# A change to a kernel

A Trainium2 kernel in Tile. Each change is traced through the code before it is run; then its result is given, and at the end why.

## The inputs

From the reference program:

~~~python
D_MODEL = 1024
BATCH = 1
SEQ = 256
DEPTH = 1
CONV_DIM = D_MODEL
CONV_KERNEL = 31
SSM_EXPAND = 2
SSM_DIM = SSM_EXPAND * D_MODEL
SSM_HEAD_DIM = 64
SSM_HEADS = SSM_DIM // SSM_HEAD_DIM
SSM_GROUPS = 4
SSM_STATE = 128
SSM_CONV = 4
SSM_CHUNK = 128
SSM_BC = 2 * SSM_GROUPS * SSM_STATE
FFN_DIM = 2816
FFN_CONV = 3
DN_ALPHA = (2 * DEPTH) ** 0.25
DN_BETA = (8 * DEPTH) ** -0.25
LN_EPS = 1e-5
RMS_EPS = 1e-5
IN_SIZES = (2 * CONV_DIM, SSM_DIM, SSM_DIM + SSM_BC, SSM_HEADS, D_MODEL, D_MODEL)
IN_DIM = sum(IN_SIZES)
MOBA_HEADS = 8
MOBA_HEAD_DIM = 64
MOBA_BLOCK = 256
MOBA_TOPK = 3
MOBA_Q_CHUNK = 64
DIFF_HEADS = 4
DIFF_HEAD_DIM = 64
ATTN_Q_BLOCK = 128
ROPE_THETA = 10000.0
N_GROUPS = 4
EXPERTS_PER_GROUP = 8
N_EXPERTS = N_GROUPS * EXPERTS_PER_GROUP
EXPERT_TOPK = 2
D_EXPERT = 512
NORM_EPS = 1e-6
NEG_INF = -1e30
MOBA_WIDTH = MOBA_HEADS * MOBA_HEAD_DIM
DIFF_QK_WIDTH = DIFF_HEADS * 2 * DIFF_HEAD_DIM
DIFF_V_WIDTH = DIFF_HEADS * 2 * DIFF_HEAD_DIM
def setup_inputs(seed=0):
    out = dict(first_inputs(seed))
    for name, value in second_inputs(seed + 1).items():
        if name != "x":
            out[name + "_2"] = value
    return out
def setup_inputs(seed=0):
    import zlib
    import numpy as np
    out = dict(_drawn_inputs(seed))
    spreads = {}
    factors = {'conv_dw_b': 6.866,
     'conv_ln_g': 5.606,
     'conv_ln_b': 8.0,
     'ssm_conv_b': 8.0,
     'ssm_d': 8.0,
     'ssm_norm_w': 3.841,
     'ffn_dw_b': 6.535,
     'b_ada_2': 2.769,
     'norm1_g_2': 8.0,
     'lambda_q1_2': 6.506,
     'lambda_k1_2': 5.391,
     'lambda_k2_2': 5.193,
     'diff_subln_g_2': 8.0,
     'norm2_g_2': 4.307,
     'b_group_2': 6.414,
     'b_expert_2': 8.0,
     'final_g_2': 2.947}
    for name, (base, spread) in spreads.items():
        noise = np.random.default_rng([zlib.crc32(name.encode()), seed]).standard_normal(out[name].shape)
        drawn = base * np.exp(spread * noise) if base else spread * noise
        out[name] = jnp.asarray(drawn.astype(out[name].dtype))
    for name, factor in factors.items():
        out[name] = (out[name] * factor).astype(out[name].dtype)
    return out
~~~

## The kernel

This version passes the check below. Parts that the changes do not touch are left out, as marked.

~~~python
import math
from contextlib import ExitStack
import numpy as np
import concourse.bass as bass
import concourse.tile as tile
from concourse import mybir
from concourse._compat import with_exitstack
from concourse.masks import make_identity
F32 = mybir.dt.float32
F32R = mybir.dt.float32r
BF16 = mybir.dt.bfloat16
U32 = mybir.dt.uint32
I32 = mybir.dt.int32
AF = mybir.ActivationFunctionType
ALU = mybir.AluOpType
AX = mybir.AxisListType
PSUM = bass.MemoryType.PSUM
P = 128
T = 256
D = 1024
KD = 8
NH = 32
NE = 32
CAP = 64
UNIT = 2048
HALF = 1024
HL = 4
RING, RINGX, RINGA, RINGC, RINGB = 5, 5, 3, 4, 5
FFN = 2816
CK = 31
LN_EPS = 1e-5
RMS_EPS = 1e-5
NORM_EPS = 1e-6
ALPHA = 2.0 ** 0.25
LAM_INIT = 0.8 - 0.6 * math.exp(-0.3 * 0)
NEG = -1e30
def _units():
    u = []
    def chan(name, src, col, n, kt=8):
        step = min(n, UNIT // kt)
        for j in range(n // step):
            u.append((f"{name}{j}", src, 0, kt, col + step * j, step))
    def tok(name, src, col, kt):
        for k in range(0, kt, 4):
            u.append((f"{name}_{k // 4}", src, k, min(4, kt - k), col, 512))
    for j in range(4):
        chan(f"glu{j}a", "w_in", 256 * j, 256)
        chan(f"glu{j}g", "w_in", 1024 + 256 * j, 256)
    xb = 4096
    for g in range(4):
        u.append((f"bc{g}", "w_in", 0, 8, (xb + 2048 + 128 * g, xb + 2560 + 128 * g), 256))
        chan(f"xs{g}", "w_in", xb + 512 * g, 512)
        tok(f"z{g}", "w_in", 2048 + 512 * g, 8)
    chan("ga", "w_in", 7200, 1024)
# ... lines 55 to 64 left out
    for n in range(2):
        tok(f"dn{n}", "w_ffn_down", 512 * n, 22)
    for i, s in enumerate(("qm", "km", "vm", "qd", "kd", "vd")):
        tok(s, "w_in_2", 512 * i, 8)
    chan("gm", "w_in_2", 3072, 1024)
    chan("gd", "w_in_2", 4096, 1024)
    chan("pm", "w_proj_moba_2", 0, 1024, 4)
    chan("pd", "w_proj_diff_2", 0, 1024, 4)
    for n in range(2):
        tok(f"wu{n}", "w_out_2", 512 * n, 8)
    return u
UNITS = _units()
OFFSET = {}
# ... lines 78 to 81 left out
PP = [
# ... lines 83 to 87 left out
PPO = {}
for _l in (PP, PP2):
    _o = 0
    for _n, _w in _l:
        PPO[_n] = (_l is PP2, _o)
        _o += _w
NPP, NPP2 = (sum(w for _, w in l) for l in (PP, PP2))
RS = [
# ... lines 96 to 98 left out
RSO = {}
# ... lines 100 to 103 left out
NRS = _o
ROWS = ["ln_in_g", "ln_in_b", "ln1_g", "ln1_b", "ln2_g", "ln2_b", "final_g_2"]
def _unit(w, k0, kt, c, n):
    w = w[k0 * P:(k0 + kt) * P]
    w = np.concatenate([w[:, s:s + n // 2] for s in c], axis=1) if isinstance(c, tuple) else w[:, c:c + n]
    return w.reshape(kt, P, n).transpose(1, 0, 2).reshape(-1)
def layout(inp):
    a = {k: np.asarray(v) for k, v in inp.items()}
    sq = {k: (v[0] if k not in ("ln_in_g", "ln_in_b", "final_g_2") else v) for k, v in a.items()}
    out = {"x": sq["x"]}
    out["stream"] = np.concatenate([_unit(sq[s], k0, kt, c, n) for _, s, k0, kt, c, n in UNITS])
    w = sq["w_in"][:, 7168:7200]
    out["w_dt"] = np.ascontiguousarray(w.reshape(8, P, 32).transpose(1, 0, 2))
    r = np.concatenate([sq["w_group_2"], sq["w_expert_2"]], axis=1)
    out["w_route"] = np.ascontiguousarray(r.reshape(8, P, 36).transpose(1, 0, 2))
    ex = np.empty((NE, 3, 2, P, UNIT), np.float32)
    for i, n in enumerate(("w_gate_2", "w_up_2")):
        ex[:, i] = sq[n].reshape(NE, 2, 4, P, 512).transpose(0, 1, 3, 2, 4).reshape(NE, 2, P, UNIT)
    ex[:, 2] = sq["w_down_2"].reshape(NE, 4, P, 2, 512).transpose(0, 3, 2, 1, 4).reshape(NE, 2, P, UNIT)
    out["experts"] = ex.reshape(-1)
    for key, group in (("pp", PP), ("pp2", PP2)):
        cols = []
        for n, width in group:
            v = sq[n]
            if n in ("conv_dw_w", "ssm_conv_w", "ffn_dw_w"):
                v = v.reshape(v.shape[0], -1, P).transpose(2, 1, 0).reshape(P, width)
            else:
                v = v.reshape(width, P).T
            cols.append(v)
        out[key] = np.ascontiguousarray(np.concatenate(cols, axis=1))
    out["rs"] = np.concatenate([sq[n].reshape(-1) for n, _ in RS])[None]
    out["rows"] = np.stack([sq[n].reshape(-1) for n in ROWS])
    inv = (1.0 / (np.float32(10000.0) ** (np.arange(0, 64, 2, dtype=np.float32) / np.float32(64)))).astype(np.float32)
    ang = np.arange(T, dtype=np.float32)[:, None] * inv[None, :]
    c, s = np.cos(ang).astype(np.float32), np.sin(ang).astype(np.float32)
    out["rope"] = np.concatenate([c, c, -s, s], axis=1)
    return out
class Act:
    def __init__(self, f=None, h=None, l=None):
        self.f, self.h, self.l = f, h, l
class Halves:
    def __init__(self, *parts):
        self.parts = parts
    def __getitem__(self, i):
        p, k, *r = i
        return self.parts[k // 4][(p, k % 4, *r)]
@with_exitstack
def block_kernel(ctx, tc, I, out, modes):
    nc = tc.nc
    V, S, G, PE = nc.vector, nc.scalar, nc.gpsimd, nc.tensor
    const = ctx.enter_context(tc.tile_pool(name="const", bufs=1, reuse_waits="tile"))
    ring = ctx.enter_context(tc.tile_pool(name="ring", bufs=RING, reuse_waits="tile"))
    tmp = ctx.enter_context(tc.tile_pool(name="tmp", bufs=2, reuse_waits="tile"))
    mm = ctx.enter_context(tc.tile_pool(name="mm", bufs=4, space=PSUM))
    sm = ctx.enter_context(tc.tile_pool(name="sm", bufs=2, space=PSUM))
    ss = ctx.enter_context(tc.tile_pool(name="ss", bufs=2, space=PSUM))
    ehl = ctx.enter_context(ExitStack())
    hl = ehl.enter_context(tc.tile_pool(name="hl", bufs=HL, reuse_waits="tile"))
    dense = ctx.enter_context(ExitStack())
    dcon = dense.enter_context(tc.tile_pool(name="dcon", bufs=1, reuse_waits="tile"))
    def bank(pool, name):
        return pool.tile([P, 512], F32, tag="b", name=name)
    def stream(name):
        if name in ready:
            return ready[name][0], name
        off, kt, n = OFFSET[name]
        w = ring.tile([P, UNIT], F32, tag="w", name=f"w_{name}")
        src = I["stream"][off:off + P * kt * n].rearrange("(p m) -> p m", p=P)
        nc.sync.dma_start(w[:, :kt * n], src)
        return w[:, :kt * n].rearrange("p (k n) -> p k n", k=kt), name
    pp = dcon.tile([P, NPP], F32, name="pp")
    rs = dcon.tile([P, NRS], F32, name="rs")
    pp2 = const.tile([P, NPP2], F32, name="pp2")
    res = const.tile([P, 2, D], F32, name="res")
    ident = const.tile([P, P], F32, name="ident")
    make_identity(nc, ident)
    neghalf = const.tile([P, 16], F32, name="neghalf")
    V.memset(neghalf, -0.5)
    def par(name, i=0, n=1):
        second, o = PPO[name]
        return (pp2 if second else pp)[:, o + i:o + i + n]
    def row(name, pool):
        r = pool.tile([P, D], F32, tag="row", name=f"r_{name}", bufs=2)
        i = ROWS.index(name)
        nc.sync.dma_start(r, I["rows"][i:i + 1, :].to_broadcast([P, D]))
        return r
    def rsqrt(out, in_, scale, eps):
        n = out.free_size()
        first = V.tensor_scalar(out, in_, scale, eps, op0=ALU.mult, op1=ALU.add).ins
        e = neghalf[:, :n]
        if len(out.shape) == 3:
            e = e.rearrange("p (a b) -> p a b", a=out.shape[1])
        G.tensor_tensor(out, out, e, op=ALU.pow)
        return first
    def mode_of(name):
        return modes.get(name, 3)
    sg_pool = dense.enter_context(tc.tile_pool(name="sg", bufs=2, reuse_waits="tile"))
    ada_pool = sg_pool
    def split(h, l, f):
        a = S.activation(h, f, AF.Copy)
        return a.ins, V.tensor_tensor(l, f, h.bitcast(F32), op=ALU.subtract).ins
    def split_act(a, kt, step=4):
        for k in range(0, kt, step):
            s = slice(k, min(kt, k + step))
            split(a.h[:, s], a.l[:, s], a.f[:, s])
    def act(pool, kt, name, tags=("ah", "al"), f=None):
        return Act(f, *(pool.tile([P, kt, T], F32R, tag=t, name=f"{name}_{t}") for t in tags))
    def passes(w, name):
# ... lines 212 to 223 left out
        for i, (ks, cs) in enumerate(cuts):
            h, l = (hl.tile([P, HALF], F32R, tag=t, name=f"{t}_{name}_{i}")[:, :len(ks) * len(cs)]
# ... lines 226 to 229 left out
    def order(cuts, c0, n):
        return [(k, part, w[:, k - ks[0], c0 - cs[0]:c0 - cs[0] + n]) for ks, cs, ps_ in cuts if c0 in cs
                for some in (ps_[:2], ps_[2:]) for k in ks for part, w in some]
    def keep_warm(n, pool, name):
        b = bank(pool, f"warm_{name}")
        for _ in range(n):
            PE.matmul(b[:, :P], ident, ident, start=True, stop=True)
    ready = {}
    def prepare(name):
        w, _ = stream(name)
        ready[name] = (w, passes(w, name))
# ... lines 241 to 257 left out
        def part(u, t, kt, ps_):
            m = order(ps_, 0, 512)
            for j, (k, p_, wp) in enumerate(m):
                PE.matmul(banks[t], getattr(x, p_)[:, u + k, t * P:(t + 1) * P], wp,
                          start=(u == 0 and j == 0), stop=(u + kt == ktot and j == len(m) - 1))
# ... lines 263 to 273 left out
    def units(name, n):
        return [f"{name}{j}" for j in range(n)]
    def to_chan(src, evac, name, kt=8):
        for k in range(0, kt, 2):
            b = bank(sm, f"tr_{name}_{k}").rearrange("p (c t) -> p c t", c=2)
            for c in range(2):
                for t in range(2):
                    PE.transpose(b[:, c, t * P:(t + 1) * P], src(t, k + c), ident)
            evac(k, b)
    def affine_split(a, scale, bias, name):
        def evac(k, ps_):
            f = a.f[:, k:k + 2] if a.f is not None else sg_pool.tile([P, 2, T], F32, tag="sg", name=f"f_{name}{k}")
            for c in range(2):
                if k % 4:
                    a.last = V.tensor_scalar(f[:, c, :], ps_[:, c, :], scale(k + c), bias(k + c), op0=ALU.mult, op1=ALU.add).ins
                else:
                    a.act = S.activation(f[:, c, :], ps_[:, c, :], AF.Identity, scale=scale(k + c), bias=bias(k + c)).ins
            if a.f is None:
                a.act, a.last = split(a.h[:, k:k + 2], a.l[:, k:k + 2], f)
        return evac
    rstd = []
    def mean_rstd(x, name, eps=LN_EPS):
        st = tmp.tile([P, 2, 6], F32, tag="bnst", name=f"st_{name}")
        for h in range(2):
            V.bn_stats(st[:, h, :], x[:, h * 512:(h + 1) * 512])
        mv = tmp.tile([P, 2], F32, tag="mv", name=f"mv_{name}")
        V.bn_aggr(mv, st)
        r = tmp.tile([P, 1], F32, tag="rst", name=f"rs_{name}", bufs=4)
        rstd.append(rsqrt(r, mv[:, 1:2], 1.0, eps))
        return mv[:, 0:1], r
    def norm_rows(xn, src, t, name, kind, eps=LN_EPS):
        x = src[:, t, :]
        if kind == "ln":
            mean, r = mean_rstd(x, f"{name}{t}", eps)
            if t == 0 and name in ("in", "ln1"):
                nm = tmp.tile([P, 1], F32, tag="nm", name=f"nm_{name}{t}")
# ... lines 310 to 312 left out
        r = tmp.tile([P, 1], F32, tag="rst", name=f"rs_{name}{t}", bufs=4)
        s2 = tmp.tile([P, 1], F32, tag="s2", name=f"s2_{name}{t}")
# ... lines 315 to 319 left out
    def affine_rows(dst, src, g, b, eng):
        for t in range(2):
            eng.tensor_tensor(dst[:, t, :], src[:, t, :], g, op=ALU.mult)
            eng.tensor_tensor(dst[:, t, :], dst[:, t, :], b, op=ALU.add)
    def chan4(x, t, k, name):
        b = bank(sm, f"tr_{name}_{t}{k}").rearrange("p (c t) -> p c t", c=4)
        for c in range(4):
            last = PE.transpose(b[:, c, :], x[:, t, (k + c) * P:(k + c + 1) * P], ident).ins
        return b, last
    def to_chan_split(x, a, scale, bias, name, banks, after):
        for t in range(2):
            tok = slice(t * P, (t + 1) * P)
# ... lines 332 to 341 left out
    def scale_bias(dst, src, scale, bias):
        S.activation(dst, src, AF.Identity, scale=scale, bias=bias)
    cpad = dcon.tile([P, 8, 32], F32, name="cpad")
    V.memset(cpad, 0.0)
    silu_c = const.tile([P, 8], F32, name="silu_c")
    lam = const.tile([P, 4], F32, name="lam")
    mod = const.tile([P, 48], F32, name="mod")
    def load_ada(n, w):
        for i, v in enumerate(w):
            off = OFFSET[f"ada{n}_{i}"][0]
            nc.sync.dma_start(v, I["stream"][off:off + P * UNIT].rearrange("(p m) -> p m", p=P))
            ready[f"ada{n}_{i}"] = (v.rearrange("p (k n) -> p k n", k=4), None)
    pending = []
    def step(n=1):
        for _ in range(n):
            pending.pop(0)()
    def total(n, a):
        b = bank(sm, f"sum_ada{n}")
        for c in range(4):
            PE.matmul(b[:, c:c + 1], a[:, c * P:(c + 1) * P], ones[:, 0:1], start=True, stop=True)
        V.tensor_tensor(mod[:, 4 * n:4 * n + 4], b[:, :4], par("b_ada_2", 4 * n, 4), op=ALU.add)
    def ada(n, pool=mm):
        ps_ = bank(pool, f"ps_ada{n}")
        for i in range(2):
            w, _ = stream(f"ada{n}_{i}")
            for q in range(4):
                PE.matmul(ps_[32 * q:32 * q + 32, :], cpad[:, 4 * i + q, :], w[:, q, :], start=(i == 0), stop=(i == 1))
        got = []
        def evac():
            got.append(ada_pool.tile([P, 512], F32, tag="ada", name=f"sb_ada{n}", bufs=1))
            S.activation(got[0], ps_, AF.Copy)
        pending.append(evac)
        pending.append(lambda: total(n, got[0]))
    def ada_v(n):
        a = ada_pool.tile([P, 512], F32, tag="adv", name=f"sb_ada{n}", bufs=1)
        for i in range(2):
            w, _ = stream(f"ada{n}_{i}")
            for q in range(4):
                c = silu_c[:, 4 * i + q:4 * i + q + 1]
                if i + q:
                    V.scalar_tensor_tensor(a, w[:, q, :], c, a, op0=ALU.mult, op1=ALU.add)
                else:
                    V.tensor_scalar(a, w[:, q, :], c, None, op0=ALU.mult)
        return lambda: total(n, a)
    def mod_rows(col, pool, name):
        got = []
        for h in range(2):
            b = bank(pool, f"mr_{name}{h}")
            for c in range(4):
                PE.matmul(b[:, c * P:(c + 1) * P], col[:, 4 * h + c:4 * h + c + 1].to_broadcast([P, P]), ident,
                          start=True, stop=True)
            got.append(b)
        return got
    fetched, rings = [], {"ring": ring}
    slots_ = ["ringx"] * RINGX + ["ringa"] * RINGA + ["ringc"] * RINGC + ["ring"] * RING + ["ringb"] * RINGB
    def prefetch(n):
        while n > 0 and len(fetched) < 6 * NE:
            n -= 1
            c = len(fetched)
            e, i = 2 * (c // 12) + c % 2, (c % 12) // 2
            which = slots_.pop(next(j for j, r in enumerate(slots_) if c < 6 * NE - 12 or r != "ring"))
            slots_.append(which)
            w = rings[which].tile([P, UNIT], F32, tag="w", name=f"we_{e}_{i}")
            off = (6 * e + i) * P * UNIT
            src = I["experts"][off:off + P * UNIT].rearrange("(p m) -> p m", p=P)
            step_ = UNIT // 4 if e == NE - 1 and i > 2 else UNIT
            for j in range(0, UNIT, step_):
                nc.sync.dma_start(w[:, j:j + step_], src[:, j:j + step_])
            fetched.append(w.rearrange("p (k n) -> p k n", k=4))
    erw = ctx.enter_context(ExitStack())
    with ExitStack() as e1:
        b1 = e1.enter_context(tc.tile_pool(name="b1", bufs=1, reuse_waits="tile"))
        hT = act(b1, 8, "hT")
        vpad = b1.tile([P, 8, T + CK - 1], F32, tag="vpad", name="vpad")
        cacc = b1.tile([P, 8, T], F32, tag="cacc", name="cacc")
        ynT = Act(b1.tile([P, 16, T], F32, tag="ynT", name="ynT"))
        gate = {n: b1.tile([P, 8, T], F32, name=f"gate_{n}") for n in ("ga", "gb")}
        acs = b1.tile([P, T], BF16, name="acs")
        nacs = b1.tile([P, 2, 32], F32, name="nacs")
        dt = b1.tile([P, 2, 32], F32, name="dt")
        a_ = b1.tile([P, 2, 32], F32, name="a_")
        dec = b1.tile([P, 2, 32], F32, name="dec")
        with tc.tile_pool(name="pre", bufs=1, reuse_waits="tile") as pre:
            w_dt = pre.tile([P, 8, 32], F32, name="w_dt")
            x_sb = pre.tile([P, 2, D], F32, name="x_sb")
# ... lines 427 to 429 left out
            xn0 = pre.tile([P, 2, D], F32, name="xn0")
            hT.f = pre.tile([P, 8, T], F32, name="hTf")
# ... lines 432 to 438 left out
            with tc.issue_after(hT.last), tc.issue_after(hT.act):
                ident_b = dcon.tile([P, P], BF16, name="ident_b")
                V.tensor_copy(ident_b, ident)
                ones = dcon.tile([P, P], F32, name="ones")
                V.memset(ones, 1.0)
                upper = dcon.tile([P, P], F32, name="upper")
                G.affine_select(out=upper, in_=ones, pattern=[[1, P]], compare_op=ALU.is_ge, fill=0.0, base=0, channel_multiplier=-1)
                strict = dcon.tile([P, P], F32, name="strict")
                G.affine_select(out=strict, in_=ones, pattern=[[-1, P]], compare_op=ALU.is_gt, fill=0.0, base=0, channel_multiplier=1)
                before_b = const.tile([P, P], BF16, name="before_b")
                V.tensor_tensor(before_b, upper, ident, op=ALU.subtract)
                pick = dcon.tile([P, 32], BF16, name="pick")
                V.tensor_tensor(pick, ident[:, 0:32], ident[:, 32:64], op=ALU.add)
                V.tensor_tensor(pick, pick, ident[:, 64:96], op=ALU.add)
                ones_b = const.tile([P, P], BF16, name="ones_b")
                V.memset(ones_b, 1.0)
                strict_b = dcon.tile([P, P], BF16, name="strict_b")
                V.tensor_scalar(strict_b, strict, NEG, None, op0=ALU.mult)
                slots = const.tile([P, CAP], F32, name="slots")
# ... lines 458 to 462 left out
            for j in range(4):
                pa, pg = gemm_chan([f"glu{j}a0", f"glu{j}g0"], hT)
                sg = sg_pool.tile([P, 2, T], F32, tag="sg", name=f"sg{j}")
# ... lines 466 to 472 left out
            wd = [pre.tile([P, 8, 32], F32R, name=f"w_dt_{i}") for i in "hl"]
# ... lines 474 to 478 left out
            dtT = pre.tile([32, T], F32, name="dtT")
# ... lines 480 to 483 left out
            def s32(name):
                return pre.tile([P, 2, 32], F32, name=name)
# ... lines 486 to 500 left out
            lt = pre.tile([P, 64], F32, name="lt")
# ... lines 502 to 509 left out
            ah = pre.tile([P, 32], F32, name="ah")
# ... lines 511 to 513 left out
            a3 = pre.tile([P, 2, 3, 32], F32, name="a3")
# ... lines 515 to 518 left out
            rest = pre.tile([P, T], F32, name="rest")
# ... lines 520 to 527 left out
        def tap(i, k):
            o = cacc[:, i, :]
            if k == 0:
                V.tensor_scalar(o, vpad[:, i, 0:T], par("conv_dw_w", i * CK), par("conv_dw_b", i), op0=ALU.mult, op1=ALU.add)
            else:
                V.scalar_tensor_tensor(o, vpad[:, i, k:k + T], par("conv_dw_w", i * CK + k), o, op0=ALU.mult, op1=ALU.add)
        def conv4(dst, ps_, c):
            S.activation(dst, ps_, AF.Identity, scale=par("ssm_conv_w", 4 * c + 3), bias=par("ssm_conv_b", c))
            for s in range(1, 4):
                V.scalar_tensor_tensor(dst[:, s:], ps_[:, :T - s], par("ssm_conv_w", 4 * c + 3 - s), dst[:, s:],
                                       op0=ALU.mult, op1=ALU.add)
        ssd = {}
        with tc.tile_pool(name="grp", bufs=1, reuse_waits="tile") as grp:
            def ssd_in(g):
                (pbc,) = gemm_chan([f"bc{g}"], hT)
                bcT = grp.tile([P, 2, T], F32, tag="bcT", name=f"bcT{g}", bufs=2)
# ... lines 544 to 546 left out
                xsT = grp.tile([P, 4, T], F32, tag="xsT", name=f"xsT{g}")
# ... lines 548 to 551 left out
                zs = grp.tile([P, 2, 512], F32, tag="zs", name=f"zs{g}", bufs=2)
# ... lines 553 to 555 left out
            def ssd_core(g):
                bcT, xsT, zs = ssd.pop(g)
                h8 = slice(8 * g, 8 * g + 8)
                xh = grp.tile([P, 2, 512], F32, tag="xh", name=f"xh{g}")
                xd = grp.tile([P, 2, 512], F32, tag="xd", name=f"xd{g}")
# ... lines 561 to 572 left out
                b0 = grp.tile([P, P], F32, tag="b0", name=f"b0{g}")
                S.activation(b0, pb[:, :P], AF.Copy)
                xw = grp.tile([P, 512], F32, tag="xw", name=f"xw{g}")
# ... lines 576 to 579 left out
                st = grp.tile([P, 512], F32, tag="st", name=f"st{g}")
                S.activation(st, pst, AF.Copy)
                yg = grp.tile([P, 2, 512], F32, tag="yg", name=f"yg{g}")
                for c in range(2):
# ... lines 584 to 586 left out
                    cb = grp.tile([P, P], F32, tag="cb", name=f"cb{g}{c}", bufs=2)
                    S.activation(cb, pcb[:, :P], AF.Copy)
                    ems = []
                    for q in range(2):
                        psg = bank(ss, f"sg{g}{c}{q}").rearrange("p (h l) -> p h l", h=4)
                        em = grp.tile([P, 4, P], F32, tag="em", name=f"em{g}{c}{q}", bufs=2)
# ... lines 593 to 607 left out
                    yo = grp.tile([P, 512], F32, tag="xw", name=f"yo{g}{c}")
# ... lines 609 to 615 left out
                    s2 = grp.tile([P, 1], F32, tag="gs2", name=f"gs2{g}{c}", bufs=2)
                    S.activation(yo, y, AF.Square, accum_out=s2)
                    r = grp.tile([P, 1], F32, tag="gr", name=f"gr{g}{c}", bufs=2)
                    rsqrt(r, s2, 1.0 / 512, RMS_EPS)
                    S.activation(y, y, AF.Copy, scale=r)
                def evac(k, ps_):
                    for i in range(2):
                        S.activation(ynT.f[:, 4 * g + k + i, :], ps_[:, i, :], AF.Copy, scale=par("ssm_norm_w", 4 * g + k + i))
# ... lines 624 to 640 left out
        rw = erw.enter_context(tc.tile_pool(name="rw", bufs=1, reuse_waits="tile", side="right"))
        late = e1.enter_context(tc.tile_pool(name="late", bufs=1, reuse_waits="tile"))
        ynT.h, ynT.l = (late.tile([P, 16, T], F32R, tag=f"ynT_{i}", name=f"ynT_{i}") for i in "hl")
        split_act(ynT, 16)
        def ssm_out(j):
            (ps_,) = gemm_chan([f"ws{2 * j}", f"ws{2 * j + 1}"], ynT)
            gt = gate["gb"][:, 2 * j:2 * j + 2, :]
            V.scalar_tensor_tensor(gt, gt, 1.0, ps_, op0=ALU.add, op1=ALU.mult)
# ... lines 649 to 654 left out
        def pair_sums(x, name):
            s_ = sg_pool.tile([P, 2, T], F32, tag="sg", name=f"pair_{name}")
            V.tensor_tensor(s_, x[:, 0:2, :], x[:, 2:4, :], op=ALU.add)
            for i in (4, 6):
                V.tensor_tensor(s_, s_, x[:, i:i + 2, :], op=ALU.add)
            return s_
# ... lines 661 to 675 left out
        crs = late.tile([P, 2], F32, name="crs")
# ... lines 677 to 689 left out
        for n, i in ((4, "h"), (5, "l")):
            w = late.tile([P, 2, UNIT], F32, tag=f"ynT_{i}", name=f"w_ada{n}")
            load_ada(n, (w[:, 0], w[:, 1]))
        rg, rb = row("ln1_g", rw), row("ln1_b", rw)
        mixhl = b1.tile([P, 16, T], F32R, tag="ynT", name="mixhl")
# ... lines 695 to 710 left out
    with ExitStack() as e2:
        b2 = e2.enter_context(tc.tile_pool(name="b2", bufs=1, reuse_waits="tile"))
        xn1 = b2.tile([P, 2, D], F32, tag="xn1", name="xn1")
        first, last = (norm_rows(xn1, res, t, "ln1", "ln", 4 * LN_EPS) for t in range(2))
# ... lines 715 to 721 left out
        w_ada = [b2.tile([P, UNIT], F32, name=f"w_ada{i}") for i in range(3)]
        class Last:
            def __getitem__(self, i):
                return cv[0][i[0], i[1] - 20, i[2]]
        guT.f = Last()
        for j in range(11):
# ... lines 728 to 731 left out
            if j == 2:
# ... lines 733 to 736 left out
                load_ada(7, (w_ada[2], b2.tile([P, UNIT], F32, tag="xn1", name="w_ada3")))
            cv = []
            for b, ps_ in enumerate(banks):
                o = b2.tile([P, 2, T], F32, tag=f"cv{b}", name=f"cv{b}_{j}", bufs=2)
# ... lines 741 to 750 left out
        load_ada(8, [b2.tile([P, UNIT], F32, tag=i, name=f"w_ada8{i}") for i in ("ah", "al")])
# ... lines 752 to 760 left out
        xr = ring.tile([P, UNIT], F32, tag="w", name="xr").rearrange("p (t c) -> p t c", t=2)
# ... lines 762 to 774 left out
    with ExitStack() as e3:
        dense.close()
        b3o = e3.enter_context(tc.tile_pool(name="b3o", bufs=1, reuse_waits="tile"))
        sg_pool = e3.enter_context(tc.tile_pool(name="sg2", bufs=2, reuse_waits="tile"))
        ec = e3.enter_context(ExitStack())
        dcon = ec.enter_context(tc.tile_pool(name="dcon2", bufs=1, reuse_waits="tile"))
        ada_pool = dcon
        ident_b = dcon.tile([P, P], BF16, name="ident_b2")
        ones = dcon.tile([P, P], F32, name="ones2")
        mask_b = dcon.tile([P, P], BF16, name="mask_b")
        rs = dcon.tile([P, 36], F32, name="rs2")
        w_rt = dcon.tile([P, 8, 36], F32, name="w_rt")
        rope = dcon.tile([P, 2, 128], F32, name="rope")
        eo = e3.enter_context(ExitStack())
        b3 = eo.enter_context(tc.tile_pool(name="b3", bufs=1, reuse_waits="tile"))
        eu = eo.enter_context(ExitStack())
        b3u = eu.enter_context(tc.tile_pool(name="b3u", bufs=1, reuse_waits="tile"))
        uT = act(b3u, 8, "uT", f=b3.tile([P, 8, T], F32, tag="gate_gm", name="uTf"))
        nc.sync.dma_start(rope, I["rope"].rearrange("(t p) c -> p t c", p=P))
        ob = RSO["b_group_2"]
# ... lines 795 to 803 left out
        rings["ringx"] = ctx.enter_context(tc.tile_pool(name="ringx", bufs=RINGX, reuse_waits="tile", side="right"))
        gate2 = {n: b3.tile([P, 8, T], F32, tag=f"gate_{n}", name=f"gate_{n}") for n in ("gm", "gd")}
        att = eu.enter_context(tc.tile_pool(name="att", bufs=1, reuse_waits="tile"))
        erot = eu.enter_context(ExitStack())
        rot = erot.enter_context(tc.tile_pool(name="rot", bufs=1, reuse_waits="tile"))
        def rotated(name):
            o = (b3o if name in ("qm", "km", "kd") else att).tile([P, 4, T], F32, tag=name, name=f"{name}T")
            for t, ps_ in enumerate(gemm_tok(name, uT, 8, early=2 * (name == "qm"))):
                p4 = ps_.rearrange("p (h s d) -> p h s d", h=8, s=2)
                ab2 = rot.tile([P, 2, 512], F32, tag=f"r{t}", name=f"r{t}_{name}")
# ... lines 814 to 826 left out
        def values(name):
            o = (b3o if name == "vm" else att).tile([P, 2, 512], F32, tag=name, name=f"{name}V")
            for t, ps_ in enumerate(gemm_tok(name, uT, 8)):
                S.activation(o[:, t, :], ps_, AF.Copy)
            return o
        def softmax_parts(qT, kT, i, name):
# ... lines 833 to 840 left out
            for h in range(2):
                mx = sof.tile([P, 2], F32, tag="mx", name=f"mx_{name}{i}{h}", bufs=4)
# ... lines 843 to 845 left out
                pr = sof.tile([P, 384], F32, tag="pr", name=f"pr_{name}{i}{h}", bufs=4)
                sm_ = sof.tile([P, 2], F32, tag="sums", name=f"su_{name}{i}{h}", bufs=4)
# ... lines 848 to 852 left out
        def transposed(pr, name):
            tb = bank(sm, f"pt_{name}")
            for i in range(3):
                PE.transpose(tb[:, i * P:(i + 1) * P], pr[:, i * P:(i + 1) * P], ident)
            o = sof.tile([P, 384], F32, tag="pT", name=f"pT_{name}", bufs=3)
            V.tensor_copy(o, tb[:, :384])
            return o
        halves = (slice(0, P), slice(P, 384))
        def gates(n):
            for j in range(4):
                (ps_,) = gemm_chan([f"{n}{j}"], uT)
                S.activation(gate2[n][:, 2 * j:2 * j + 2, :], ps_, AF.Tanh, scale=0.5)
                if n == "gm":
                    prefetch(1)
# ... lines 867 to 884 left out
        sof = eu.enter_context(tc.tile_pool(name="sof", bufs=1, reuse_waits="tile"))
# ... lines 886 to 902 left out
        ds = att.tile([P, 2, 4], F32, name="ds")
        gsub = att.tile([P, 1], F32, name="gsub")
        V.tensor_scalar(gsub, par("diff_subln_g_2"), 1.0 - LAM_INIT, None, op0=ALU.mult)
        for i in range(4):
# ... lines 907 to 919 left out
            for t in range(2):
                sq = sg_pool.tile([P, 2, T], F32, tag="sg", name=f"sq{i}{t}")
# ... lines 922 to 924 left out
        def evac3(k, ps_):
            h = odT.h[:, k:k + 2, :]
            S.activation(h, ps_, AF.Copy, scale=gsub)
            V.scalar_tensor_tensor(odT.l[:, k:k + 2, :], ps_, gsub, h.bitcast(F32), op0=ALU.mult, op1=ALU.subtract)
# ... lines 929 to 935 left out
        moe = ctx.enter_context(tc.tile_pool(name="moe", bufs=1, reuse_waits="tile", side="right"))
        rings["ringa"] = ctx.enter_context(tc.tile_pool(name="ringa", bufs=RINGA, reuse_waits="tile", side="right"))
        def osb(name):
            return moe.tile([P, 2, 512], F32, tag="osb", name=name)
        g1 = osb("g1")
        g2 = moe.tile([P, 2, 512], F32, name="g2")
        for h, b in enumerate(mod_rows(mod[:, 16:24], sm, "g1")):
            S.activation(g1[:, h], b, AF.Copy)
        s2 = moe.tile([P, 8], F32, name="s2")
        V.tensor_scalar(s2, mod[:, 32:40], 1.0, None, op0=ALU.add)
        V.tensor_tensor(s2, s2, par("norm2_g_2", 0, 8), op=ALU.mult)
        rq = moe.tile([P, 2, 2], F32, name="rq")
        wr = moe.tile([P, 8, 36], F32, name="wr")
# ... lines 949 to 952 left out
        lgb = moe.tile([P, 36], F32, name="lgb")
        V.tensor_tensor(lgb, shw[:, :36], rs, op=ALU.add)
        prefetch(RINGA)
        mgT = Act(None, *(Halves(*(b3o.tile([P, 4, T], F32R, tag=t, name=f"mgT_{t}") for t in tags))
# ... lines 957 to 966 left out
        rings["ringc"] = ctx.enter_context(tc.tile_pool(name="ringc", bufs=RINGC, reuse_waits="tile", side="right"))
        for n in range(2):
            hh = slice(n * 512, (n + 1) * 512)
            for t, ps_ in enumerate(gemm_tok(f"wu{n}", mgT, 8, early=n)):
                g = sg_pool.tile([P, 512], F32, tag="sg", name=f"wug{n}{t}")
# ... lines 972 to 976 left out
    moe2 = ctx.enter_context(tc.tile_pool(name="moe2", bufs=1, reuse_waits="tile"))
    rings["ringb"] = ctx.enter_context(tc.tile_pool(name="ringb", bufs=RINGB, reuse_waits="tile"))
    prefetch(RING + RINGB)
    def small(name, shape, dt=F32):
        return moe2.tile([P, *shape], dt, name=name)
# ... lines 982 to 987 left out
    rt = er.enter_context(tc.tile_pool(name="rt", bufs=1, reuse_waits="tile"))
    def temp(name, shape, dt=F32):
        return rt.tile([P, *shape], dt, tag=name, name=name)
# ... lines 991 to 995 left out
    def top(x, name):
        m8, i8, p8 = temp(f"m_{name}", [8]), temp(f"i_{name}", [8], U32), temp(f"p_{name}", [8])
        V.max(out=m8, in_=x)
        V.max_index(out=i8, in_max=m8, in_values=x)
        V.tensor_copy(p8, i8)
        return m8, p8
    xT = [moe2.tile([P, 1024], F32, tag="xg", name="x2T0"), osb("x2T1").rearrange("p a b -> p (a b)")]
# ... lines 1003 to 1021 left out
    def gather(p):
        oh = moe2.tile([P, 2, 2, CAP], F32, tag="oh", name=f"oh{p}")
        xb = [bank(ss, f"xg{p}{h}") for h in range(2)]
        if p:
            for t in range(2):
                place_x(p, oh, t)
            for h in range(2):
                for t in range(2):
                    for k in range(4 * h, 4 * h + 4):
                        collect(oh, xb, k, t)
        return oh, xb
    def place(dst, p, t, w):
        for e in range(2):
            q = slice(2 * p + e, 2 * p + e + 1)
            i = V.tensor_scalar(dst[:, t, e], slots, pos[:, t, q], w(q), op0=ALU.is_equal, op1=ALU.mult)
        return i.ins
    def place_x(p, oh, t):
        return place(oh, p, t, lambda q: r2[:, t:t + 1])
    def collect(oh, xb, k, t):
        c = slice((k % 4) * P, (k % 4 + 1) * P)
        PE.matmul(xb[k // 4][:, c], res[:, t, k * P:(k + 1) * P], oh[:, t].rearrange("p e c -> p (e c)"),
                  start=(k % 4 == 0 and t == 0), stop=(k % 4 == 3 and t == 1))
    def spread(p, xb):
        xg = moe2.tile([P, 8, P], F32, tag="xg", name=f"xg{p}")
        for k in range(8):
            src = xb[k // 4][:, (k % 4) * P:(k % 4 + 1) * P]
            if k % 2:
                V.tensor_scalar(xg[:, k, :], src, s2[:, k:k + 1], mod[:, 24 + k:25 + k], op0=ALU.mult, op1=ALU.add)
            else:
                scale_bias(xg[:, k, :], src, s2[:, k:k + 1], mod[:, 24 + k:25 + k])
        return xg
# ... lines 1053 to 1061 left out
        oh = [temp(f"oh{t}{i}", [32]) for i in range(2)]
# ... lines 1063 to 1078 left out
    def weights():
        for t, (gm, em, oh) in enumerate(found):
            ng, gs, w, gx = temp(f"ng{t}", [2]), temp(f"gs{t}", [1]), temp(f"w{t}", [2]), temp(f"gx{t}", [4])
            V.tensor_scalar(ng[:, 0:1], gm[:, 0:1], -1.0, None, op0=ALU.mult)
# ... lines 1083 to 1087 left out
            V.tensor_tensor(w[:, 1:2], w[:, 1:2], w[:, 0:1], op=ALU.mult)
            V.tensor_scalar(wte[:, t], oh[0], w[:, 0:1], None, op0=ALU.mult)
            V.scalar_tensor_tensor(wte[:, t], oh[1], w[:, 1:2], wte[:, t], op0=ALU.mult, op1=ALU.add)
        PE.matmul(ppos[:, 64:96], ones_b, selb[:, 0], start=True, stop=False)
        PE.matmul(ppos[:, 64:96], ones_b, selb[:, 1], start=False, stop=True)
        cmax = temp("cmax", [1])
        V.tensor_reduce(cmax, ppos[:, 64:96], axis=AX.X, op=ALU.max)
        V.tensor_copy(cmax_i, cmax)
        V.scalar_tensor_tensor(wover, pos, float(CAP), wte, op0=ALU.is_ge, op1=ALU.mult)
    with tc.issue_after(placed):
        weights()
    er.close()
    mo3 = ctx.enter_context(tc.tile_pool(name="mo3", bufs=1, reuse_waits="tile"))
    def hid(name):
        return mo3.tile([P, 512], F32, tag="hid", name=name)
    def hdt(name):
        return mo3.tile([P, 4, P], F32, tag="hdT", name=name)
    def past_capacity():
        full = nc.values_load(cmax_i[0:1, 0:1], min_val=0, max_val=T)
        with tc.If(full > CAP):
            every_expert()
    def every_expert():
        xr = ring.tile([P, 2, D], F32, tag="w", name="xr2")
        for t in range(2):
            V.tensor_scalar(xr[:, t], res[:, t], r2[:, t:t + 1], None, op0=ALU.mult)
        hT2 = ring.tile([P, 8, T], F32, tag="w", name="hT2")
        for k in range(0, 8, 2):
            b = bank(ss, f"tr_h2_{k}").rearrange("p (c t) -> p c t", c=2)
            for c in range(2):
                for t in range(2):
                    PE.transpose(b[:, c, t * P:(t + 1) * P], xr[:, t, (k + c) * P:(k + c + 1) * P], ident)
                scale_bias(hT2[:, k + c, :], b[:, c, :], s2[:, k + c:k + c + 1], mod[:, 24 + k + c:25 + k + c])
        ecount = moe.tile([P, 1], F32, name="ecount")
        V.memset(ecount, 0.0)
        with tc.For_i(0, NE, 1) as e:
            msk = mo3.tile([P, 2, NE], F32, name="msk")
            wcol = moe.tile([P, 2], F32, name="wcol")
            V.tensor_scalar(msk, slots[:, None, :NE].to_broadcast([P, 2, NE]), ecount, None, op0=ALU.is_equal)
            V.tensor_tensor(msk, msk, wover, op=ALU.mult)
            V.tensor_reduce(wcol, msk, axis=AX.X, op=ALU.add)
            V.tensor_scalar(ecount, ecount, 1.0, None, op0=ALU.add)
            def unit(i, t):
                u = ring.tile([P, UNIT], F32, tag="w", name=f"wo_{i}{t}")
                nc.sync.dma_start(u, I["experts"][bass.ds(e * (6 * P * UNIT) + i * (P * UNIT), P * UNIT)].rearrange("(p m) -> p m", p=P))
                return u.rearrange("p (k n) -> p k n", k=4)
            for t in range(2):
                pgu = [bank(sm, f"og{t}{i}") for i in range(2)]
                for i in range(4):
                    u = unit(i, t)
                    for k in range(4):
                        PE.matmul(pgu[i // 2], hT2[:, 4 * (i % 2) + k, t * P:(t + 1) * P], u[:, k, :],
                                  start=(i % 2 == 0 and k == 0), stop=(i % 2 == 1 and k == 3))
                hd = hid(f"ohid{t}")
                S.activation(hd, pgu[0], AF.Silu)
                V.tensor_tensor(hd, hd, pgu[1], op=ALU.mult)
                b = bank(ss, f"oht{t}")
                for f in range(4):
                    PE.transpose(b[:, f * P:(f + 1) * P], hd[:, f * P:(f + 1) * P], ident)
                hdT = hdt(f"ohdT{t}")
                S.activation(hdT, b.rearrange("p (f c) -> p f c", f=4), AF.Copy)
                dg = mo3.tile([P, P], F32, tag="cm", name=f"dg{t}")
                V.tensor_scalar(dg, ident, wcol[:, t:t + 1], None, op0=ALU.mult)
                ob = osb(f"oosb{t}")
                for h in range(2):
                    u = unit(4 + h, t)
                    pd = bank(sm, f"opd{t}{h}")
                    for f in range(4):
                        PE.matmul(pd, hdT[:, f, :], u[:, f, :], start=(f == 0), stop=(f == 3))
                    V.tensor_tensor(ob[:, h, :], pd, g2[:, h, :], op=ALU.mult)
                    PE.matmul(acc[t][h], dg, ob[:, h, :], start=False, stop=False)
    def g2_rows():
        for h, b in enumerate(mod_rows(mod[:, 40:48], sm, "g2")):
            S.activation(g2[:, h], b, AF.Copy)
    acc = [[bank(mm, f"acc{t}{h}") for h in range(2)] for t in range(2)]
    oh, xb = gathered
    xg = spread(0, xb)
    for p in range(NE // 2):
        last = p == NE // 2 - 1
        if last:
            past_capacity()
        w = [fetched[12 * p + 2 * i:12 * p + 2 * i + 2] for i in range(6)]
        ow = mo3.tile([P, 2, 2, CAP], F32, tag="ow", name=f"ow{p}")
        for t in range(2):
            place(ow, p, t, lambda q: wte[:, t, q])
        owf = ow.rearrange("p t e c -> p t (e c)")
        cm = mo3.tile([P, T], F32, tag="cm", name=f"cm{p}")
        b = bank(ss, f"cm{p}")
        for t in range(2):
            PE.transpose(b[:, t * P:(t + 1) * P], owf[:, t, :], ident)
        V.tensor_copy(cm, b[:, :T])
        pgu = [bank(sm, f"pg{p}"), bank(sm, f"pu{p}")]
        for i in range(4):
            for k in range(4):
                for e in range(2):
                    PE.matmul(pgu[i // 2][64 * e:64 * e + 64, :], xg[:, 4 * (i % 2) + k, 64 * e:64 * e + 64], w[i][e][:, k, :],
                              start=(i % 2 == 0 and k == 0), stop=(i % 2 == 1 and k == 3))
        hd = hid(f"hid{p}")
        S.activation(hd, pgu[0], AF.Silu)
        b = bank(ss, f"ht{p}")
        hdT = hdt(f"hdT{p}")
        for j in range(2):
            c = slice(j * T, (j + 1) * T)
            V.tensor_tensor(hd[:, c], hd[:, c], pgu[1][:, c], op=ALU.mult)
            for f in (2 * j, 2 * j + 1):
                PE.transpose(b[:, f * P:(f + 1) * P], hd[:, f * P:(f + 1) * P], ident)
            S.activation(hdT[:, 2 * j:2 * j + 2], b[:, c].rearrange("p (f c) -> p f c", f=2), AF.Copy)
        if last:
            fgr = moe2.tile([P, 2, 512], F32, tag="xg", name="fgr")
            nc.sync.dma_start(fgr.rearrange("p h c -> p (h c)"), I["rows"][len(ROWS) - 1:].to_broadcast([P, D]))
        if p == 0:
            g2_rows()
        ob = osb(f"osb{p}")
        def add_up(h):
            for t in range(2):
                m = PE.matmul(acc[t][h], cm[:, t * P:(t + 1) * P], ob[:, h, :], start=(p == 0), stop=last)
            return m.ins
        def down(h):
            pd = bank(sm, f"pd{p}{h}")
            for f in range(4):
                for e in range(2):
                    PE.matmul(pd[64 * e:64 * e + 64, :], hdT[:, f, 64 * e:64 * e + 64], w[4 + h][e][:, f, :],
                              start=(f == 0), stop=(f == 3))
            V.tensor_tensor(ob[:, h, :], pd, g2[:, h, :], op=ALU.mult)
        down(0)
        if last:
            with tc.issue_after(add_up(0)):
                down(1)
        else:
            down(1)
            add_up(0)
        add_up(1)
        if 8 <= p < 12:
            t, h = (p - 8) // 2, p % 2
            PE.matmul(acc[t][h], ident, res[:, t, h * 512:(h + 1) * 512], start=False, stop=False)
        prefetch(12)
        if not last:
            oh, xb = gather(p + 1)
            xg = spread(p + 1, xb)
    y = ring.tile([P, 2, D], F32, tag="w", name="y")
    yg = ring.tile([P, 2, 512], F32, tag="w", name="yg")
    q = moe.tile([P, 2, 2], F32, name="fq")
    for h in range(2):
        for t in range(2):
            S.activation(y[:, t, h * 512:(h + 1) * 512], acc[t][h], AF.Square, scale=D ** -0.5, accum_out=q[:, t, h:h + 1])
    rr = [moe.tile([P, 1], F32, name=f"fr{t}") for t in range(2)]
    for t, r in enumerate(rr):
        V.tensor_tensor(yg[:, t], acc[t][1], fgr[:, 1], op=ALU.mult)
        V.tensor_scalar(r, q[:, t, 0:1], q[:, t, 1:2], NORM_EPS, op0=ALU.add, op1=ALU.add)
        G.tensor_tensor(r, r, neghalf[:, 0:1], op=ALU.pow)
    for t, r in enumerate(rr):
        V.scalar_tensor_tensor(y[:, t, :512], acc[t][0], r, fgr[:, 0], op0=ALU.mult, op1=ALU.mult)
        S.activation(y[:, t, 512:], yg[:, t], AF.Copy, scale=r)
        for h in range(2):
            hh = slice(h * 512, (h + 1) * 512)
            nc.sync.dma_start(out[t * P:(t + 1) * P, hh], y[:, t, hh])
WSJ = 1
MODES = {n: 4 for n in ("ws0", "ws1", "ws2", "ws3", "wo1_1", "dn1_5", "qm_1", "glu0a0")}
def kernel(**inputs):
    import concourse.bacc as bacc
    from concourse.bass_utils import run_bass_kernel_spmd as run
    arrays = {f"in_{k}": v for k, v in layout(inputs).items()}
    nc = bacc.Bacc("TRN2", target_bir_lowering=False, num_devices=1)
    I = {k[3:]: nc.dram_tensor(k, v.shape, mybir.dt.from_np(v.dtype), kind="ExternalInput").ap() for k, v in arrays.items()}
    o = nc.dram_tensor("out_0", (T, D), F32, kind="ExternalOutput").ap()
    with tile.TileContext(nc) as tc:
        block_kernel(tc, I, o, MODES)
    r = run(nc, [arrays], core_ids=[0])
    return r.results[0]["out_0"].reshape(1, T, D)
~~~

## The check

Each version is built for the chip and then run in the instruction-level simulator with its race detector on. The run must end, and the outputs must be finite and agree with the reference within bounds. A version can fail by a data race, a semaphore race, a deadlock, NaN or inf, wrong values, a read of memory that it has not written, or a refusal by the build. The simulator fills memory that was never written with NaN and refuses most reads of bytes that still belong to an earlier tile. Tile gives a tile its slot at its first write; tiles of one tag take their slots in the order in which the code first writes them, while other ready work may be reordered; a deadlock over slots is found when the kernel is built.

## Change 1, to the kernel above

~~~diff
--- before.py
+++ after.py
@@ -25,7 +25,7 @@
 UNIT = 2048
 HALF = 1024
 HL = 4
-RING, RINGX, RINGA, RINGC, RINGB = 5, 5, 3, 4, 5
+RING, RINGX, RINGA, RINGC, RINGB = 5, 5, 3, 4, 6
 FFN = 2816
 CK = 31
 LN_EPS = 1e-5
@@ -1161,6 +1161,16 @@
     acc = [[bank(mm, f"acc{t}{h}") for h in range(2)] for t in range(2)]
     oh, xb = gathered
     xg = spread(0, xb)
+    waiting = None
+    done = None
+    def after(ins):
+        return tc.issue_after(ins) if ins is not None else ExitStack()
+    def add_up(cm, obs, hs=(0, 1), stop=False):
+        for h in hs:
+            for i, o in enumerate(obs):
+                for t in range(2):
+                    m = PE.matmul(acc[t][h], cm[:, t * P:(t + 1) * P], o[:, h, :], start=False, stop=stop and i == 1)
+        return m.ins
     for p in range(NE // 2):
         last = p == NE // 2 - 1
         if last:
@@ -1170,59 +1180,76 @@
         for t in range(2):
             place(ow, p, t, lambda q: wte[:, t, q])
         owf = ow.rearrange("p t e c -> p t (e c)")
-        cm = mo3.tile([P, T], F32, tag="cm", name=f"cm{p}")
-        b = bank(ss, f"cm{p}")
-        for t in range(2):
-            PE.transpose(b[:, t * P:(t + 1) * P], owf[:, t, :], ident)
-        V.tensor_copy(cm, b[:, :T])
         pgu = [bank(sm, f"pg{p}"), bank(sm, f"pu{p}")]
-        for i in range(4):
-            for k in range(4):
-                for e in range(2):
-                    PE.matmul(pgu[i // 2][64 * e:64 * e + 64, :], xg[:, 4 * (i % 2) + k, 64 * e:64 * e + 64], w[i][e][:, k, :],
-                              start=(i % 2 == 0 and k == 0), stop=(i % 2 == 1 and k == 3))
+        with after(done):
+            for i in range(4):
+                for k in range(4):
+                    for e in range(2):
+                        m = PE.matmul(pgu[i // 2][64 * e:64 * e + 64, :], xg[:, 4 * (i % 2) + k, 64 * e:64 * e + 64], w[i][e][:, k, :],
+                                      start=(i % 2 == 0 and k == 0), stop=(i % 2 == 1 and k == 3))
         hd = hid(f"hid{p}")
         S.activation(hd, pgu[0], AF.Silu)
-        b = bank(ss, f"ht{p}")
-        hdT = hdt(f"hdT{p}")
-        for j in range(2):
-            c = slice(j * T, (j + 1) * T)
-            V.tensor_tensor(hd[:, c], hd[:, c], pgu[1][:, c], op=ALU.mult)
-            for f in (2 * j, 2 * j + 1):
-                PE.transpose(b[:, f * P:(f + 1) * P], hd[:, f * P:(f + 1) * P], ident)
-            S.activation(hdT[:, 2 * j:2 * j + 2], b[:, c].rearrange("p (f c) -> p f c", f=2), AF.Copy)
+        m = m.ins
+        with after(m):
+            if waiting:
+                m = add_up(*waiting)
+            elif p == 0:
+                for t in range(2):
+                    for h in range(2):
+                        m = PE.matmul(acc[t][h], ident, res[:, t, h * 512:(h + 1) * 512], start=True, stop=False).ins
+        with after(m):
+            b = bank(ss, f"ht{p}")
+            hdT = hdt(f"hdT{p}")
+            for j in range(2):
+                c = slice(j * T, (j + 1) * T)
+                V.tensor_tensor(hd[:, c], hd[:, c], pgu[1][:, c], op=ALU.mult)
+                for f in (2 * j, 2 * j + 1):
+                    m = PE.transpose(b[:, f * P:(f + 1) * P], hd[:, f * P:(f + 1) * P], ident).ins
+                S.activation(hdT[:, 2 * j:2 * j + 2], b[:, c].rearrange("p (f c) -> p f c", f=2), AF.Copy)
         if last:
             fgr = moe2.tile([P, 2, 512], F32, tag="xg", name="fgr")
             nc.sync.dma_start(fgr.rearrange("p h c -> p (h c)"), I["rows"][len(ROWS) - 1:].to_broadcast([P, D]))
-        if p == 0:
-            g2_rows()
-        ob = osb(f"osb{p}")
-        def add_up(h):
+        with after(m):
+            if p == 0:
+                g2_rows()
+            if not last:
+                oh, xb = gather(p + 1)
+                xg = spread(p + 1, xb)
+            b = bank(ss, f"cm{p}")
             for t in range(2):
-                m = PE.matmul(acc[t][h], cm[:, t * P:(t + 1) * P], ob[:, h, :], start=(p == 0), stop=last)
-            return m.ins
+                m = PE.transpose(b[:, t * P:(t + 1) * P], owf[:, t, :], ident).ins
+            wpl = mo3.tile([P, 1], F32, tag="wpl", name=f"wpl{p}")
+            V.tensor_reduce(wpl, b[:, :T], axis=AX.X, op=ALU.add)
+            cm = mo3.tile([P, T], F32R, tag="cm", name=f"cm{p}")
+            V.tensor_scalar(cm, b[:, :T], 0.0, None, op0=ALU.not_equal)
+        obs = [moe.tile([P, 2, 512], F32R, tag=t, name=f"{t}{p}") for t in ("osb", "obl")]
         def down(h):
             pd = bank(sm, f"pd{p}{h}")
             for f in range(4):
                 for e in range(2):
-                    PE.matmul(pd[64 * e:64 * e + 64, :], hdT[:, f, 64 * e:64 * e + 64], w[4 + h][e][:, f, :],
-                              start=(f == 0), stop=(f == 3))
-            V.tensor_tensor(ob[:, h, :], pd, g2[:, h, :], op=ALU.mult)
-        down(0)
+                    m = PE.matmul(pd[64 * e:64 * e + 64, :], hdT[:, f, 64 * e:64 * e + 64], w[4 + h][e][:, f, :],
+                                  start=(f == 0), stop=(f == 3))
+            o = hid(f"ob{p}{h}")
+            V.scalar_tensor_tensor(o, pd, wpl, g2[:, h, :], op0=ALU.mult, op1=ALU.mult)
+            split(obs[0][:, h, :], obs[1][:, h, :], o)
+            return m.ins
+        with after(m):
+            done = down(0)
         if last:
-            with tc.issue_after(add_up(0)):
+            with after(done):
+                done = add_up(cm, obs, (0,), True)
+            with after(done):
                 down(1)
+            add_up(cm, obs, (1,), True)
         else:
-            down(1)
-            add_up(0)
-        add_up(1)
-        if 8 <= p < 12:
-            t, h = (p - 8) // 2, p % 2
-            PE.matmul(acc[t][h], ident, res[:, t, h * 512:(h + 1) * 512], start=False, stop=False)
+            with after(done):
+                done = down(1)
+            waiting = (cm, obs)
+            if p == NE // 2 - 2:
+                with after(done):
+                    done = add_up(*waiting)
+                waiting = None
         prefetch(12)
-        if not last:
-            oh, xb = gather(p + 1)
-            xg = spread(p + 1, xb)
     y = ring.tile([P, 2, D], F32, tag="w", name="y")
     yg = ring.tile([P, 2, 512], F32, tag="w", name="yg")
     q = moe.tile([P, 2, 2], F32, name="fq")
@@ -1246,7 +1273,7 @@
     import concourse.bacc as bacc
     from concourse.bass_utils import run_bass_kernel_spmd as run
     arrays = {f"in_{k}": v for k, v in layout(inputs).items()}
-    nc = bacc.Bacc("TRN2", target_bir_lowering=False, num_devices=1)
+    nc = bacc.Bacc("TRN2", target_bir_lowering=False, num_devices=1, dynamic_dma_scratch_size=2048)
     I = {k[3:]: nc.dram_tensor(k, v.shape, mybir.dt.from_np(v.dtype), kind="ExternalInput").ap() for k, v in arrays.items()}
     o = nc.dram_tensor("out_0", (T, D), F32, kind="ExternalOutput").ap()
     with tile.TileContext(nc) as tc:
~~~

### Trace

1. The hunks, in order.
- `RINGB` 5 to 6: one more 8 KiB slot in pool `ringb`, one more entry in `slots_`, and `prefetch(RING + RINGB)` becomes 11.
- New `waiting`, `done`, `after`, and an `add_up(cm, obs, hs, stop)` over two operand tiles, always `start=False`.
- Loop: the transposes for `cm` move later; gate/up matmuls go behind `done`; `add_up` of the previous pair follows them; at p=0 `res` goes into `acc` with `start=True`; then `ht`, next `gather`/`spread`, `cm`.
- `cm` becomes an F32R 0/1 mask; new `wpl` [P,1] (mo3); `obs` is `osb` plus new tag `obl` (moe), both F32R; `down` uses `hid` tiles and `split`.
- Tail: p=14 flushes `waiting`; p=15 adds its own halves. The `res` matmuls at p 8..11 and the late gather are removed.
- `dynamic_dma_scratch_size=2048`.

2. Does the algebra hold? Before, `cm` held the routing weight at (slot, token), and `ob` was `pd * g2`. Now `V.tensor_reduce(wpl, b[:, :T], axis=AX.X, op=ALU.add)` sums a slot's row over 256 tokens, and `cm` is 1 where that row is non-zero. `place` multiplies slot equality by `wte`, which is built from the two one-hots `oh[0]`, `oh[1]`, so unselected tokens contribute 0. A slot with one selected token gives wpl = its weight and one 1. An empty slot gives wpl = 0 and a zero mask row. The product mask × wpl × pd × g2 equals the old one. The derivation of `pos` is left out; one selected token per slot is what a capacity position means, and `gather` rests on it too.

3. Does F32R lose precision? 0 and 1 are exact. `split(obs[0][:, h, :], obs[1][:, h, :], o)` makes h a Copy into F32R and l = o − h, and `add_up` sums both over `enumerate(obs)`. The rounding of h is recovered by l. Closed.

4. Are the new operands legal? `tensor_reduce` and `tensor_scalar` each read one PSUM tensor. `V.scalar_tensor_tensor(o, pd, wpl, g2[:, h, :])` has one PSUM tensor, a [P,1] SBUF scalar and one SBUF tensor; the Trainium skill (PSUM) allows at most one PSUM tensor input on VectorE, and pointer scalars do not count. All write SBUF. Shapes: `o` [128,512], `pd` [128,512], `g2[:, h, :]` [128,512]. Matmul: lhsT [128,128], rhs [128,512], both F32R, output one bank. Legal.

5. Is the accumulation opened before anything adds? p=0: `waiting` is None, so the `elif p == 0` branch writes all four `acc` banks with `start=True`. p=1: `add_up` of pair 0, `start=False`. p=8: pair 7. p=14: first pair 13, then its own at the flush. p=15: `waiting` is None and p≠0, so nothing there; the halves (0,) and (1,) follow with stop on i==1. Pairs 0..15 are each added once, and `res` once. `acc` fills the four mm banks alone, so no other `first_mm` touches those zero regions. `res` is already the source of `collect`, so it is final here.

6. Does the overflow path interfere? At p=15 `past_capacity()` runs before new tiles. It takes tags `cm`, `osb`, `hid`, `hdT`. The flush `if p == NE // 2 - 2` has read `cm14` and `obs14` earlier in the code, so their slots can be freed before the `If`. Its matmuls use `start=False, stop=False` on opened banks. Sound.

7. Can single-slot tags deadlock? `cm{p}` needs `cm{p-1}` read: `add_up(*waiting)` stands before it in trip p. `osb`/`obl` of p need the same reader, also earlier. `hid`: `hid{p}`, then `ob{p}0` after the `ht` transposes, `ob{p}1` after `split` of `ob{p}0`, then `hid{p+1}` after `split` of `ob{p}1`. `xg{p+1}` needs the gate/up matmuls of p, earlier. `ow{p+1}` needs the `cm{p}` transposes, earlier. No reader is emitted after its successor's write.

8. PSUM slots. `sm` (2): pg, pu, at p=0 mr0, mr1, then pd0, pd1. pg is freed by Silu, pu by the two multiplies; mr by the `g2` copies; pd by `scalar_tensor_tensor`. `ss` (2): ht, xg0, xg1, cm. xg1 takes over ht after its two S copies; cm takes over xg0 after `spread` has read it; `spread` waits on its collect matmuls, written before it, and on earlier gate/up matmuls. At p=15 there is no gather: ht, cm. Every wait points backwards.

9. Do the added queue edges close a cycle? On PE, the chain is gate/up, `add_up` or `res`, `ht`, (g2, collect, cm transposes), down(0), down(1), next gate/up. Each `m` or `done` is an `.ins` taken earlier in code order: `m = m.ins`, `return m.ins`, the transposes' `.ins`. At p=0 `done` is None and `after` returns an empty `ExitStack`. Acyclic. One doubt: at p=15 `done` dates from before the `If`, so an edge crosses it. It points backwards; no printed line shows how the builder treats it.

10. Is `g2` written before `down`? At p=0 `g2_rows()` stands before `down(0)`. `wpl` and `cm` of p are written before `down` and `add_up` of p. `fgr` takes `xg` after `xg15` is read.

11. Ring arithmetic. Slots: 5+3+4+5+6 = 23. If 12 tiles were fetched before (the x and c calls are partly left out), `prefetch(11)` brings 23. End of p=0 fetches tiles 23..34, reusing 0..11, all read in p=0. End of p=7: 107..118 over 84..95, pair 7. End of p=13: 179..190. A round starts at 161: ringx 161-165, ringa 166-168, ringc 169-172, ring 173-177, ringb 178-183. The guard `c < 6 * NE - 12` starts at 180; then ringx takes 184-188 and ringa 189-191. Tile 191 reuses 168, read in p=14. Ring's last tiles 173-177 belong to pair 14, so `xr2`, `wo_*`, `y` and `yg` can take the ring.

12. Space. Growth: 8192 for the ringb slot, 4096 for `obl`, a few bytes for `wpl`: 12288 and some. The Trainium skill (SBUF) gives 16 KiB per partition for the DMA-descriptor scratch; 16384 − 2048 = 14336 is returned if the argument is per partition. About 2 KiB spare over a layout that fitted. In the earlier phase only `obl` is extra. Does anything need the scratch? It serves SWDGE; the printed DMAs are all `nc.sync.dma_start`, HWDGE, which has no SBUF ring.

13. Weighing. No fault was found. The riskiest new access is the delayed `add_up` of `cm{p-1}` and `obs{p-1}` in single-slot tags; it is closed by `m = add_up(*waiting)` standing before the writes of `cm{p}` and `obs{p}`, and by the flush at p=14 ahead of the `If`. Residual doubt lies with the edge across the `If` and the scratch size. The forecast is that the version passes.

Verdict before the run: it passes the check (chance of passing: 78 in 100).

### Result

The version passed the check. It also gave the right result on a Trainium2 chip.

## Why change 1 passed

A near version deadlocked:

~~~text
DeadlockException: Deadlock detected!
Tile dg0_10727 (needed by I-10638, BassTileConditionalBlock from kernel.py::1107) is waiting for a slot of tag 'cm' of pool 'mo3' (bufs=1); all of that tag's slots are held by cm14_10589.
Tile fgr_10864 (needed by I-10865, InstDMACopy from kernel.py::1210) is waiting for a slot of tag 'xg' of pool 'moe2' (bufs=1); all of that tag's slots are held by xg15_10575.
If the tiles on a line above must be live at the same time, raise bufs= for their tag or give some of them another tag.
  line 1274, in kernel: with tile.TileContext(nc) as tc:
~~~

From that version to this one:

~~~diff
--- before.py
+++ after.py
@@ -1190,8 +1190,9 @@
         hd = hid(f"hid{p}")
         S.activation(hd, pgu[0], AF.Silu)
-        with after(m.ins):
+        m = m.ins
+        with after(m):
             if waiting:
                 m = add_up(*waiting)
-            else:
+            elif p == 0:
                 for t in range(2):
                     for h in range(2):
@@ -1245,4 +1246,8 @@
                 done = down(1)
             waiting = (cm, obs)
+            if p == NE // 2 - 2:
+                with after(done):
+                    done = add_up(*waiting)
+                waiting = None
         prefetch(12)
     y = ring.tile([P, 2, D], F32, tag="w", name="y")
~~~

The weak point is the conditional at p=15. Delaying `add_up` by one trip leaves `cm14` unread until after `past_capacity()`, whose body writes `dg` under tag `cm` of `mo3`, which has one slot. What keeps it right is `if p == NE // 2 - 2:` with `done = add_up(*waiting)`: pair 14 is added in its own trip, so the reader of `cm14` stands before the conditional.

The near version lacks that flush. Its message names the blocked wait, and the code closes the cycle: `dg0` waits for `cm` held by `cm14`, needed by the `BassTileConditionalBlock`. The release of `cm14` needs the `add_up` that the code writes behind that block. The second line, `fgr` waiting for `xg15`, likely follows from it, since the gate/up matmuls that read `xg15` also stand behind the block. The rule comes from the message, with Tile's statement that an `If` is scheduled as one unit.

The flush sets `waiting = None`, so at p=15 the old `else:` would have reopened all four `acc` banks with `start=True` (not run). `elif p == 0:` prevents this, and `m = m.ins` leaves `m` usable when neither branch is taken.

The trace in hindsight. Step 6 decided it: it put the reads of `cm14` and `obs14` before the `If`; step 7 covered the single-slot tags and step 5 the trip with `waiting` None. Recounted: 5+3+4+5+6 = 23 slots, a round starting at 7 × 23 = 161, and 8192 + 4096 = 12288 bytes against 14336 returned. Step 2 rested on the left-out derivation of `pos`, step 11 on a guess of 12 earlier fetches, and step 12 on the scratch argument counting per partition. The pass settles, for the build, that the `done` edge across the `If` is accepted and that the layout fits; the correct result on the chip agrees.

To carry over. When a consumer is moved one loop trip later, check whether a conditional block in the next trip writes the same single-slot tag; if so, write the delayed read before that block, or, as the message says, raise `bufs=` for the tag or give some of the tiles another tag; and its first-trip branch must not fire again once the queue is emptied.
